# A change to a kernel

A Trainium2 kernel in raw Bass. Each change is traced through the code before it is run; then its result is given, and at the end why.

## The inputs

From the reference program:

~~~python
D_MODEL = 1024
BATCH = 1
SEQ = 512
DEPTH = 1
DEC_BATCH = 8
DEC_SEQ = 4
PAST_LEN = 256
PAGE_SIZE = 128
HEAD_DIM = 64
H_A = 4
DSA_PAIRS = ((128, 1), (512, 4), (2048, 16))
H_B_GROUP = 2
H_B = H_B_GROUP * len(DSA_PAIRS)
H_C = 6
W_A = H_A * HEAD_DIM
W_B = H_B * HEAD_DIM
W_C = H_C * HEAD_DIM
N_BRANCH = 3
MLSTM_CHUNK = 64
FORGET_BIAS = 3.0
MOBA_BLOCK = 256
MOBA_TOPK = 3
MOBA_QCHUNK = 64
REL_BUCKETS = 32
REL_MAX_DIST = 2048
D_FF = ((8 * D_MODEL + 3 * 256 - 1) // (3 * 256)) * 256
SPLIT_SIZES = (W_A, W_A, W_A, W_A, H_A, H_A, W_B, W_B, W_B, W_C, W_C, W_C, N_BRANCH * D_MODEL)
N_IN = sum(SPLIT_SIZES)
SPLIT_IDX = [int(i) for i in np.cumsum(SPLIT_SIZES)[:-1]]
EPS = 1e-6
kernel_name = 'hybrid_mlstm_dilated_moba_decoder_step'
~~~

The reference program's inputs, by name, type and shape:

~~~text
x_prompt: float32 [1, 512, 1024]
x_sample: float32 [8, 4, 1024]
state_mlstm_C: float32 [1, 8, 4, 64, 64]
state_mlstm_n: float32 [1, 8, 4, 64]
state_mlstm_m: float32 [1, 8, 4]
cache_dsa_kv1: float32 [1, 8, 128, 2, 2, 64]
cache_dsa_kv2: float32 [1, 8, 256, 2, 2, 64]
cache_dsa_kv3: float32 [1, 8, 256, 2, 2, 64]
cache_moba_k: float32 [1, 20, 128, 6, 64]
cache_moba_v: float32 [1, 20, 128, 6, 64]
page_table: int32 [8, 2]
norm_mix: float32 [1, 1024]
w_in: float32 [1, 1024, 6408]
b_if: float32 [1, 8]
mlstm_gain: float32 [1, 256]
rel_bias: float32 [32, 12]
w_br_a: float32 [1, 256, 1024]
w_br_b: float32 [1, 384, 1024]
w_br_c: float32 [1, 384, 1024]
w_out: float32 [1, 1024, 1024]
norm_ffn: float32 [1, 1024]
w_gate_up: float32 [1, 1024, 5632]
w_down: float32 [1, 2816, 1024]
norm_final: float32 [1024]
~~~

## The kernel

This version passes the check below. Parts that the changes do not touch are left out, as marked.

~~~python
from contextlib import ExitStack
import numpy as np
import concourse.bass as bass
from concourse import mybir
ALU = mybir.AluOpType
ACT = mybir.ActivationFunctionType
AXX = mybir.AxisListType.X
F32 = mybir.dt.float32
F32R = mybir.dt.float32r
P = 128
D = 1024
KD = D // P
TP, NB, TB = 512, 8, 4
TS = NB * TB
T = TP + TS
HALF = (256, T - 256)
NT = TP // P
HD = 64
# ... lines 19 to 27 left out
HEADS = 12
# ... lines 29 to 53 left out
C_ID, C_CM, C_SM, C_BM, C_NM = 0, 128, 256, 288, 296
# ... lines 55 to 79 left out
class Steps:
    def __init__(self, eng, sem):
        self.eng, self.sem, self.n = eng, sem, 0
    def do(self, ins):
        ins.then_inc(self.sem, 1)
        self.n += 1
        return self.n
    def sync(self):
        self.eng.wait_ge(self.sem, self.n)
    def then(self, ins):
        self.do(ins)
        self.sync()
class Side:
    END = 1e9
    def __init__(self, *programs):
        self.programs = [[next(p, self.END), p] for p in programs]
    def until(self, time):
        while True:
            first = min(self.programs, key=lambda p: p[0])
            if first[0] > time:
                return
            first[0] = next(first[1], self.END)
def build(nc, I, O, X):
    with ExitStack() as ctx:
# ... lines 104 to 108 left out
        def sem(name):
            if name not in sems:
                sems[name] = ctx.enter_context(nc.semaphore(name))
            return sems[name]
        class Map:
            def __init__(self, at, size=None):
                self.at = at
                self.end = top - 64 if size is None else at + size
            def __call__(self, name, shape, dt=F32):
                n = 4 * int(np.prod(shape[1:]))
                assert self.at + n <= self.end, (name, self.at, n, self.end)
                t = nc.alloc_sbuf_tensor_at(name, shape, dt, offset=self.at)
                self.at += n + (-n % 64)
                return t
        keep = Map(low)
        con = keep("con", [P, C_W])
        ident = con[:, C_ID:C_ID + P]
# ... lines 126 to 139 left out
        sq_at = keep.at
        sq = keep("sq", [P, 2, T])
        region = keep.at
        TB4 = 4 * T
        a_q = region
        a_g0 = a_q + 8 * TB4
        a_k = a_g0 + 13824
        a_v = a_k + 8 * TB4
        a_a = a_v + 15360
        a_b = a_a + 14720
        a_s = a_b + 12288
        qT = Map(a_q)("qT", [P, 8, T])
# ... lines 152 to 214 left out
        m = Map(a_q + 5 * TB4, 3 * TB4)
        scan = m("scan", [HA, 2, T])
        Vb = m("Vb", [TS, NB, HD + 1])
        m = Map(a_k + 5 * TB4, 3 * TB4)
        kws = m("kws", [TS, HA * HD])
# ... lines 220 to 232 stand in the diff
        nb4 = m("nb4", [P, 3, TB])
        mx4 = m("mx4", [P, 4])
        dn4 = m("dn4", [P, 4])
        m = Map(a_v)
# ... lines 237 to 246 left out
        acc = ctx.enter_context(nc.psum_tensor("acc", [P, 8, 512], F32))
# ... lines 248 to 263 left out
        def gates(j):
            for g in range(3):
                for n in range(2):
                    info[len(blocks) + n] = ("gate", j, 2 * g + n)
                add_load([(0, 0, rows(w_in, 0, KD, N_GATE + g * D + 2 * j * P, 256))], KD)
# ... lines 269 to 290 left out
        for n, (parts, _) in enumerate(loads):
# ... lines 292 to 296 left out
        holder, before = {}, {}
# ... lines 298 to 334 left out
        def load_weights(sp, n):
            parts, ncol = loads[n]
# ... lines 337 to 349 left out
        def split_lo(dve, w):
# ... lines 351 to 356 left out
            nc.vector.tensor_tensor(split_block(w_lo, w), raw_block(w), split_block(w_hi, w).bitcast(F32),
                                    ALU.subtract).then_inc(w_lo_done, 1)
        def products(pe, side, w, x_hi, x_lo, kx=0, part=None, late=False):
# ... lines 360 to 410 left out
        def store_tok(pool, t):
            pool.wait_ge(sem("tok_done"), 2 * t + 2)
            prompt, sample = token_place(t)
# ... lines 414 to 416 left out
            if name[1] == "b":
# ... lines 418 to 423 left out
                pool.dma_start(dst, sample).then_inc(done, 16)
            else:
# ... lines 426 to 429 left out
                pool.dma_start(dst, sample).then_inc(done, 16)
# ... lines 431 to 438 left out
        for u, (i, heads) in enumerate(units):
            off, mine = 0, []
            for h in heads:
                k0 = 0
                mine.append(len(segs))
                segs.append((u, i, h, k0, off))
                off += P * (i + 1 - k0)
            unit_segs.append(mine)
            widths.append(off)
# ... lines 448 to 454 stand in the diff
        def scores_in(u):
# ... lines 456 to 467 left out
        NC4 = (1, 2, 2, 2, 2, 2)
        Q_ORDER = (1, 3, 0, 4, 2, 5)
# ... lines 470 to 475 stand in the diff
            ring_count.append((ring_count[n - 4] if n >= 4 else 0) + (16 if q < 3 else 256))
# ... lines 477 to 488 left out
        def y_made(n):
            return strided(qT[:, n, 0:TP]) if n in (3, 4) else y_part(qT, n)
# ... lines 491 to 493 left out
        def x_pair(b):
            return (xT[:, 2 * (b % 4):2 * (b % 4) + 2, HB * (b // 4):HB * (b // 4 + 1)],
                    acc[:, b, :].rearrange("p (k n) -> p k n", n=HB))
        A_OFF = (0, 512, 896, 1152)
        SET = {name: n + 1 for n, name in enumerate(("ones", "eps", "one", "zp_even", "zp_odd", "ssx", "va", "qpa", "ha",
                                                     "qpad", "qs", "s4"))}
        with nc.Block() as blk:
            @blk.sync
            def _(sp):
                def beside():
# ... lines 504 to 521 left out
                    for n, time in enumerate(when):
                        yield T_SA + time
# ... lines 524 to 526 left out
                            sp.wait_ge(sem("new4"), 2)
                            sp.wait_ge(sem("v_stored"), 32 * 6)
# ... lines 529 to 535 stand in the diff
                        if q < 3:
                            c = NB * LW[q] // P
                            src = caches[q].rearrange("o b (c p) s h d -> p (o b c) s (h d)", p=P)
                            sp.dma_start(ring[n % 4][:, 0:c, :], src[:, :, s, :]).then_inc(ring_in[n % 4], 16)
                        else:
                            cache = I["cache_moba_k"] if what == "k" else I["cache_moba_v"]
                            for m, page in enumerate(pages):
                                src = cache[0, bass.ds(page, 1)].rearrange("o p h d -> p (o h d)")
                                sp.dma_start(ring[n % 4][:, m, :], src[:, P * (q - 3):P * (q - 2)]).then_inc(ring_in[n % 4], 16)
                    for g in range(3):
                        yield 66 + 4 * g
                        n = LW[g]
                        sp.dma_start(o_skv[g][0, :, 0:n - TB].rearrange("b w s h d -> b (w s h d)"),
                                     caches[g][0, :, TB:n].rearrange("b w s h d -> b (w s h d)")).then_inc(sem("moved_up"), 16)
                side = Side(beside())
# ... lines 551 to 583 left out
            def _(pool):
                st = Steps(pool, sem("pool_step"))
                def set_to(ap, value, name):
                    nc.gpsimd.memset(ap, value).then_inc(sem("pool_set"), 1)
                    pool.wait_ge(sem("pool_set"), SET[name])
# ... lines 589 to 605 left out
                pool.dma_start(X["tab"][:, 0:HEADS * REV].rearrange("o (h u) -> (o h) u", u=REV), tab[:, 0:REV]).then_inc(sem("tab_out"), 16)
# ... lines 607 to 619 left out
                def factors():
# ... lines 621 to 623 left out
                    for s in range(2):
                        at = 2 * 2 * NT * P * s
                        pool.dma_start(st_row[:, s, 0, :], bass.AP(X["st"].tensor, at, [[P, 2 * NT], [1, P]])).then_inc(sem("f_moved"), 16)
# ... lines 627 to 631 left out
                    pool.dma_start(bass.AP(X["F"].tensor, 0, [[P, 2 * NT], [1, P]]), F_exp[:, 0, :]).then_inc(sem("f_moved"), 16)
# ... lines 633 to 636 left out
                    for j in range(2):
                        pool.dma_start(F_all[HD * j:HD * (j + 1), :, :],
                                       bass.AP(X["F"].tensor, TP * j, [[0, HD], [2 * TP, 2], [1, TP]])).then_inc(sem("f_moved"), 16)
# ... lines 640 to 655 left out
                bias_tiles(TTf[:, :, :], HEADS * REV + P - 1, FAR_U).then_inc(sem("ttb_in"), 16)
# ... lines 657 to 663 left out
                bias_tiles(TTc[:, :, :], 6 * REV + P - 1, REV).then_inc(sem("ttc_in"), 16)
                for t in tb[4:]:
# ... lines 666 to 672 stand in the diff
                pool.wait_ge(sem("o_mm"), ND + len(segs))
                set_to(S4[0:HD, 0, 0:P], NEG, "s4")
                for head in range(HEADS):
                    half, q = divmod(head // 2, 3)
                    w = P * NC4[head // 2]
                    r0 = HD * half + TS * (head % 2)
                    src = bass.AP(X["rev"].tensor, REV * head + TP - 1 - w,
                                  [[4 * REV_W, NB], [REV_W - 1, TB], [1, w + TB]])
                    pool.dma_start(S4[r0:r0 + TS, q, 2 * P - w:2 * P + TB], src).then_inc(sem("mask_in"), 16)
                for k in range(KD):
                    for c in (1, 2):
                        pool.wait_ge(sem("gated"), 3 * k + c + 1)
                        st.then(nc.gpsimd.tensor_tensor(mt[:, 0, :], mt[:, 0, :], gated_part(k, c), ALU.add))
                    nc.gpsimd.nop().then_inc(sem("mg_done"), 1)
# ... lines 687 to 693 left out
            def _(pe):
                def rstd_rows():
                    yield 1.3
                    pe.wait_ge(sem("pool_set"), SET["ssx"])
                    pe.wait_ge(sem("xt_dve"), 6)
                    pe.wait_ge(sem("xt_act"), 2)
                    for i in range(NT + 1):
                        n = P if i < NT else TS
                        pe.wait_ge(sem("diag_done"), i + 1)
                        out = acc[:, 6, P * i:P * i + n] if i < NT else acc[:, 7, 64:64 + TS]
                        nc.tensor.matmul(out, ones[0:n, :], diag[0:n, i, 0:n], start=True, stop=True).then_inc(sem("rstd_mm"), 1)
                def bias_rows():
                    yield 2.1
                    pe.wait_ge(sem("oh_in"), 48)
                    pe.wait_ge(sem("rstd_done"), 2)
                    nc.tensor.matmul(acc[0:HEADS, 4, 0:512], rb[:, :], oh[:, 0:512], start=True, stop=True)
                    nc.tensor.matmul(acc[0:HEADS, 5, 0:REV - 512], rb[:, :], oh[:, 512:REV],
                                     start=True, stop=True).then_inc(sem("tab_mm"), 1)
                def turn():
                    for t, w in enumerate(turns):
                        yield w + 1 + 5 / 16
                        pe.wait_ge(acc_ev, sum_at[w] + 2)
                        if t >= 1:
                            pe.wait_ge(sem("tok_done"), 2 * t)
                        src = turned_from(t)
                        for i in range(NT):
                            ins = nc.tensor.transpose(acc[:, 2, P * i:P * (i + 1)], src[:, P * i:P * (i + 1)], ident)
                        ins.then_inc(sem("tok_tr"), 1)
                        yield w + 1 + 11 / 16
                        pe.wait_ge(sem("tok_done"), 2 * t + 1)
                        nc.tensor.transpose(acc[0:TS, 2, 0:P], src[:, TP:T], ident).then_inc(sem("tok_tr"), 1)
                def mlstm():
# ... lines 726 to 734 left out
                    nc.tensor.transpose(acc[0:TS, 3, 44:48], tails[:, TS:2 * TS], ident[0:HA, 0:HA]).then_inc(sem("bytok_tr"), 1)
                    for h in range(HA):
                        p = par(h)
                        for i in range(NT):
# ... lines 739 to 746 left out
                            nc.tensor.matmul(acc[:, 3 + u % 3, 0:TP - P * i], zp[:, h % 2, P * i:P * (i + 1)],
                                             qT[:, h // 2, P * i:TP], start=True, stop=True).then_inc(sem("a_s"), 1)
# ... lines 749 to 818 left out
                def dilated():
# ... lines 820 to 865 left out
                    nc.tensor.transpose(acc[0:32, 6, 0:P], stat[:, :, :, :, :].rearrange("p s k j i -> p (s k j i)"),
                                        ident).then_inc(sem("st_tr"), 1)
# ... lines 868 to 900 left out
                def attention():
                    for u in range(NU + 3):
                        if u < NU:
                            yield unit_time(u, 0)
                            scores(unit_segs[u][0])
                        if 3 <= u:
                            yield unit_time(u, 0.25)
                            outputs(unit_segs[u - 3][0])
                        if 2 <= u < NU + 2:
                            yield unit_time(u, 0.75)
                            turn_p(unit_segs[u - 2][0])
                def sample():
                    yield T_SA + 0.7
                    pe.wait_ge(sem("q4"), 1)
                    pe.wait_ge(sem("tok_done"), 2 * len(turns))
                    for q in range(6):
                        lo, c = HD * (q // 3), TS * (q % 3)
# ... lines 918 to 949 stand in the diff
                    for half in range(2):
                        ins = nc.tensor.matmul(acc[:, 6 + half, 0:HALF[half]], ones[:, :], two(ssq, half), start=True, stop=True)
                    ins.then_inc(sem("ssq_mm"), 1)
                def sample_outputs():
                    yield T_SA + T_P
                    pe.wait_ge(sem("p4"), 1)
                    for c in range(6):
                        ins = nc.tensor.transpose(acc[:, 3 + c // 4, P * (c % 4):P * (c % 4 + 1)],
                                                  S4[:, c // 2, P * (c % 2):P * (c % 2 + 1)], ident)
# ... lines 959 to 987 stand in the diff
                    for k in ks:
                        ins = nc.tensor.transpose(x_bank(k, i // 2)[:, P * (i % 2):P * (i % 2 + 1)],
                                                  x_tok[:, i, P * k:P * (k + 1)], ident)
# ... lines 991 to 994 left out
                nc.tensor.transpose(acc[:, 7, 0:26], vrow[:, :], ident[0:26, 0:26]).then_inc(sem("v_tr"), 1)
# ... lines 996 to 1007 left out
                side = Side(rstd_rows(), bias_rows(), turn(), mlstm(), dilated(), attention(), sample(), sample_outputs(), second_norm())
# ... lines 1009 to 1048 left out
                for i in range(NT + 1):
                    n = out_rows(i)
                    nc.tensor.matmul(acc[0:n, 7, i:i + 1], ssq[:, P * i:P * i + n], ones[:, 0:1], start=i == 0, stop=False,
                                     skip_group_check=True)
# ... lines 1053 to 1071 left out
            def _(act):
                a = Steps(act, sem("act_step"))
                def rstd_rows():
                    yield 0.1
                    act.wait_ge(sem("h_lo_done"), KD + 4)
                    for b in (4, 5):
                        nc.scalar.copy(*x_pair(b)).then_inc(sem("xt_act"), 1)
                    squares(3), squares(NT)
                    nc.scalar.activation(ssx[:, :], ssx[:, :], ACT.Sqrt, bias=eps[:, :], scale=1.0 / D).then_inc(sem("std_done"), 1)
                    yield 1.3
                    act.wait_ge(sem("rstd_mm"), NT + 1)
                    nc.scalar.copy(rstd[:, 0:TP], acc[:, 6, :]).then_inc(sem("rstd_done"), 1)
                    nc.scalar.copy(rstd[:, TP:T], acc[:, 7, 64:64 + TS]).then_inc(sem("rstd_done"), 1)
                def turn():
                    yield 4
                    act.wait_ge(sem("pool_set"), SET["va"])
# ... lines 1088 to 1107 left out
                def mlstm():
# ... lines 1109 to 1129 left out
                            act.wait_ge(sem("pool_set"), SET["zp_odd"])
                            if h >= 2:
                                act.wait_ge(sem("a_s"), NT * (h - 1))
# ... lines 1133 to 1160 left out
                def dilated():
                    def queries_of(u):
                        act.wait_ge(sem("a_s"), HA * NT)
# ... lines 1164 to 1178 left out
                    for u in range(ND + 1):
                        if u >= 1:
# ... lines 1181 to 1185 left out
                            nc.scalar.copy(PTs[:, (u - 1) % 2, 0:w], acc[:, 6, 0:w]).then_inc(sem("pt_ev"), 1)
# ... lines 1187 to 1198 left out
                    nc.scalar.copy(st_T[:, :], acc[0:32, 6, 0:P]).then_inc(sem("st_ev"), 1)
# ... lines 1200 to 1202 left out
                def one_head(u):
# ... lines 1204 to 1212 left out
                    nc.scalar.copy(zp[p:p + HD, j, 0:3 * P].rearrange("p (t n) -> p t n", n=P),
                                   qT[p:p + HD, t:t + 3, P * i:P * (i + 1)]).then_inc(sem("zp_in"), 1)
                def turned(n):
# ... lines 1216 to 1222 left out
                    nc.scalar.copy(PTs[:, n % 2, 0:w], acc[:, 6, 0:w]).then_inc(sem("pt_ev"), 1)
                def attention():
                    yield T_BLK - 0.2
                    one_head(0)
                    for u in range(NU + 3):
                        if 3 <= u:
                            yield unit_time(u, 0.1)
                            turned(unit_segs[u - 3][0])
                        if u < NU:
                            if u % 3 == 2 and u + 1 < NU:
                                yield unit_time(u, 0.3)
                                one_head(u + 1)
                            yield unit_time(u, 0.6)
                            exps(u)
                def gates():
                    for w in range(n_proj, n_merge):
                        if info[w][0] == "gate":
                            _, j, r = info[w]
                            yield w + 1.3
# ... lines 1242 to 1254 stand in the diff
                        act.wait_ge(sem("mx4"), 1)
# ... lines 1256 to 1266 stand in the diff
                            act.wait_ge(sem("y4"), 2)
                        nc.scalar.copy(y_part(y_hi, n), y_made(n)).then_inc(sem("y_hi_done"), 1)
# ... lines 1269 to 1281 left out
                def feed():
# ... lines 1283 to 1287 left out
                    for w in range(n_wout, n_gu):
# ... lines 1289 to 1295 left out
                        else:
                            k = 2 * j + r - 2
                            act.wait_ge(sem("s_done"), k + 1)
                            nc.scalar.copy(s_hi[:, k, :], gx[:, r - 2, :]).then_inc(sem("s_hi_done"), 1)
# ... lines 1300 to 1321 left out
                act.wait_ge(sem("pool_set"), SET["one"])
                nc.scalar.activation(spare[:, :], one[:, :], ACT.Sqrt)
                act.wait_ge(sem("v_tr"), 1)
                nc.scalar.copy(vecs[:, :], acc[:, 7, 0:26]).then_inc(sem("vecs_done"), 1)
                act.wait_ge(sem("pool_set"), SET["ssx"])
# ... lines 1327 to 1329 left out
                x_hi(0)
                act.wait_ge(sem("xs_tr"), 1)
# ... lines 1332 to 1338 stand in the diff
                        split_hi(act, w + 1)
                side.until(n_all + 2)
# ... lines 1341 to 1351 left out
            def _(dve):
                v = Steps(dve, sem("dve_step"))
                def evac(w, half):
# ... lines 1355 to 1405 left out
                    elif w < n_merge:
                        k = info[w][1]
                        g, n = gs[(k // 2) % 2], k % 2
                        for c in ((0,) if half == 0 else (1, 2)):
# ... lines 1410 to 1414 left out
                            for hf in range(2):
                                idx, src, ready = summed(w, 2 * c + hf)
                                dve.wait_ge(mm_done, ready)
                                nc.vector.scalar_tensor_tensor(two(gated_part(k, c), hf), two(g[:, 2 * c + n, :], hf), 1.0, src,
                                                               ALU.add, ALU.mult).then_inc(acc_ev, 1)
                            dve.wait_ge(acc_ev, summed(w, 2 * c + 1)[0] + 1)
                            nc.vector.nop().then_inc(sem("gated"), 1)
                    elif w < n_wout:
# ... lines 1423 to 1425 left out
                        nc.vector.tensor_tensor(two(xT[:, k, :], half), src, two(xT[:, k, :], half), ALU.add).then_inc(acc_ev, 1)
# ... lines 1427 to 1466 left out
                def feed():
                    for k in range(KF):
                        yield n_wout + 4 * (k // 2) + 3 + k % 2 + 0.26
                        dve.wait_ge(sem("s_hi_done"), k + 1)
                        nc.vector.tensor_tensor(s_lo[:, k, :], gx[:, k % 2, :], s_hi[:, k, :].bitcast(F32),
                                                ALU.subtract).then_inc(sem("s_lo_done"), 1)
                def merge():
                    for i, n in enumerate(Y_PART):
                        yield T_SA + T_P + len(pv) * D_PV + (0.12, 0.12, 0.2, 0.2, 0.21, 0.4, 0.5, 0.6, 0.9)[i]
                        dve.wait_ge(sem("y_hi_done"), i + 1)
                        nc.vector.tensor_tensor(y_part(y_lo, n), y_made(n), y_part(y_hi, n).bitcast(F32),
                                                ALU.subtract).then_inc(sem("y_lo_done"), 1)
                    for w in range(n_proj, n_merge):
                        if info[w][0] == "br":
                            k = info[w][1]
                            yield w + 1 + (0.35 if w + 1 < n_merge else 0.1)
                            dve.wait_ge(sem("mg_hi_done"), k + 1)
                            nc.vector.scalar_tensor_tensor(mg_lo[:, k, :], mt[:, 0, :], 0.5, mg_hi[:, k, :].bitcast(F32),
                                                           ALU.mult, ALU.subtract).then_inc(sem("mg_lo_done"), 1)
                def rstd_rows():
                    yield 0.5
                    dve.wait_ge(sem("std_done"), 1)
                    v.then(nc.vector.reciprocal(ssx[:, :], ssx[:, :]))
                    for i in range(NT + 1):
                        nc.vector.tensor_scalar(diag[:, i, :], ident, ssx[:, i:i + 1], None, ALU.mult).then_inc(sem("diag_done"), 1)
                    dve.wait_ge(sem("rstd_done"), 2)
                def bias_rows():
                    yield 2.54
                    dve.wait_ge(sem("tab_mm"), 1)
                    nc.vector.tensor_tensor(tab[:, 0:512], acc[0:HEADS, 4, 0:512], bmask[:, 0:512], ALU.add).then_inc(sem("tab_ev"), 1)
                    nc.vector.tensor_tensor(tab[:, 512:REV], acc[0:HEADS, 5, 0:REV - 512], bmask[:, 512:REV],
                                            ALU.add).then_inc(sem("tab_ev"), 1)
                    nc.vector.tensor_tensor(tab[:, REV:REV + P], acc[0:HEADS, 4, 3:512:NT], bmask[:, 3:512:NT], ALU.add).then_inc(sem("tab_ev"), 1)
                    nc.vector.memset(tab[:, REV + P:REV + FAR_U], NEG).then_inc(sem("tab_ev"), 1)
                def mlstm():
# ... lines 1502 to 1578 left out
                            dve.wait_ge(sem("a_s"), u + 1)
# ... lines 1580 to 1584 left out
                    dve.wait_ge(sem("pool_set"), SET["qpa"])
                    for h in range(HA):
                        p = par(h)
                        at = QpA[p:p + HD, h // 2, 0, 0:1]
# ... lines 1589 to 1620 left out
                    dve.wait_ge(sem("pool_set"), SET["ha"])
# ... lines 1622 to 1662 left out
                def dilated():
# ... lines 1664 to 1693 left out
                def factors():
# ... lines 1695 to 1713 left out
                    for n in range(3):
# ... lines 1715 to 1718 left out
                        nc.vector.tensor_tensor(qT[:, 2 + n, 0:TP], qT[:, 2 + n, 0:TP], F_all[:, min(n, 1), :], ALU.mult).then_inc(sem("f_dve"), 1)
                def biased(u):
# ... lines 1721 to 1731 left out
                    nc.vector.tensor_tensor(scores_in(u)[:, off:off + w], acc[:, 3 + n % 3, 0:w],
                                            bias_of(h, c0, w), ALU.add).then_inc(sem("s_used"), 1)
# ... lines 1734 to 1743 left out
                def collect(n):
# ... lines 1745 to 1747 left out
                    nc.vector.tensor_copy(qT[p:p + HD, 2 + h // 2, P * i:P * (i + 1)], acc[p:p + HD, 7, 0:P]).then_inc(sem("o_ev"), 1)
                def attention():
                    for u in range(NU + 3):
                        if u < NU:
                            yield unit_time(u, 0.3)
                            biased(u)
                        if 3 <= u:
                            yield unit_time(u, 0.5)
                            collect(unit_segs[u - 3][0])
                        if 1 <= u < NU + 1:
                            yield unit_time(u, 0.6)
                            normal(u - 1)
                def sample():
# ... lines 1761 to 1763 left out
                    nc.vector.tensor_copy(vn[:, :], v_tok[0:TS, NT, :]).then_inc(sem("new4"), 1)
                    yield T_SA + 0.4
                    dve.wait_ge(sem("pool_set"), SET["qs"])
                    for h in range(2):
                        p = HD * h
                        v.do(nc.vector.tensor_copy(Qs[p:p + HD, :, TS * h:TS * (h + 1)], qT[p:p + HD, 2:8, TP:T]))
# ... lines 1770 to 1806 stand in the diff
                    v.then(nc.vector.tensor_scalar(mx4[:, 0:3], mx4[:, 0:3], -1.0, None, ALU.mult))
                    nc.vector.nop().then_inc(sem("mx4"), 1)
                    yield T_SA + T_SM + 0.7
                    dve.wait_ge(sem("e4"), 3)
                    v.then(nc.vector.tensor_reduce(dn4[0:HD, 3:4], dn4[0:HD, 0:3], AXX, ALU.add))
                    v.then(nc.vector.tensor_copy(dn4[0:HD, 0:3], dn4[0:HD, 3:4].broadcast_to([HD, 3])))
                    v.then(nc.vector.reciprocal(dn4[:, 0:3], dn4[:, 0:3]))
                    nc.vector.tensor_tensor(S4[:, :, :], S4[:, :, :], dn4[:, 0:3].unsqueeze(2).broadcast_to([P, 3, 2 * P + TS]),
                                            ALU.mult).then_inc(sem("p4"), 1)
                def sample_collect():
                    yield T_SA + T_P + 0.03
                    dve.wait_ge(sem("pt4"), 1)
                    nc.vector.tensor_copy(PTn[:, :, :].rearrange("p g n -> p (g n)"), acc[0:TS, 5, 0:3 * P]).then_inc(sem("ptn_ev"), 1)
                    for j, (q, c) in enumerate(pv):
                        yield T_SA + T_P + 0.05 + (j - 1) * D_PV
                        half, g = divmod(q, 3)
                        if j >= 2:
# ... lines 1824 to 1830 stand in the diff
                    yield T_SA + T_P + 0.15 + len(pv) * D_PV
# ... lines 1832 to 1840 stand in the diff
                        dve.wait_ge(sem("h_hi_done"), KD * half + 2 * (k // 2) + 2)
                        sl = slice(HB * half, HB * (half + 1))
                        nc.vector.scalar_tensor_tensor(h_lo[:, k, sl], x_bank(k, half), vecs[:, k:k + 1],
                                                       h_hi[:, k, sl].bitcast(F32), ALU.mult, ALU.subtract).then_inc(sem("h_lo_done"), 1)
# ... lines 1845 to 1855 left out
                nc.vector.tensor_tensor(h_lo[:, :, TP:T], xg[:, :, :], h_hi[:, :, TP:T].bitcast(F32),
                                        ALU.subtract).then_inc(sem("xs_lo"), 1)
                x_kept(2)
                x_kept(3)
                x_lo(1)
# ... lines 1861 to 1867 stand in the diff
                        split_lo(dve, w + 1)
                    side.until(w + 0.5)
                    evac(w, 0)
                    side.until(w + 1)
# ... lines 1872 to 1907 left out
~~~

## The check

Each version is built for the chip and then run in the instruction-level simulator with its race detector on. The run must end, and the outputs must be finite and agree with the reference within bounds. A version can fail by a data race, a semaphore race, a deadlock, NaN or inf, wrong values, a read of memory that it has not written, or a refusal by the build. The simulator fills memory that was never written with NaN and refuses most reads of bytes that still belong to an earlier tile.

## Change 1, to the kernel above

~~~diff
--- before.py
+++ after.py
@@ -220,13 +220,17 @@
         hsq = m("hsq", [P, (NT + 1) * HA, HD])
         zp = Map(sq_at)("zp", [P, 2, TP])
         m = Map(a_b, 12288)
-        Qpad = m("Qpad", [P, 2, NB, P])
+        Qpad = m("Qpad", [P, 2, NB, P], F32R)
         vn = m("vn", [TS, HEADS * HD])
         kTn = m("kTn", [P, 6, TS])
         Qs = Map(a_k + 6 * TB4, 2 * TB4)("Qs", [P, 6, 2 * TS])
         ring = [Map(a_v)("ring0", [P, 16, P]), Map(a_v + 8192)("ring1", [P, 16, P]),
                 Map(a_v + 16384)("ring2", [P, 16, P]), Map(a_s)("ring3", [P, 16, P])]
-        KTs = Map(a_s + 8192, 2048)("KTs", [P, 2, 256])
+        Ppad = Map(a_b)("Ppad", [P, 2, NB, P])
+        KTs = [Map(a_a + 9216, 4096)("KTs0", [P, 2, 512], F32R), Map(sq_at, 4096)("KTs1", [P, 2, 512], F32R)]
+        low_s = Map(a_k + 6 * TB4)("low_s", [P, 3, 2 * P])
+        o_smp = Map(a_k + 6 * TB4)("o_smp", [HD, 6, P])
+        new_s = Map(a_k + 6 * TB4 + 3072)("new_s", [P, 3, TS])
         m = Map(a_s + 10240)
         S4 = m("S4", [P, 3, 2 * P + TS])
         PTn = m("PTn", [TS, 3, P])
@@ -448,7 +452,7 @@
         T_DIL, T_BLK = 18, 27
         T_ML, T_MS = 8, 12
         T_SA, T_F = 33, 29.35
-        T_QK, D_QK = 1.3, 0.042
+        T_QK, D_QK = 1.3, 0.09
         T_SM, T_P, D_PV = 3.4, 4.6, 0.05
         def unit_time(u, part):
             return T_BLK + (u + part) / 4
@@ -470,6 +474,11 @@
         V_ORDER = (3, 0, 1, 4, 2, 5)
         ring_order = [("k", q) for q in Q_ORDER] + [("v", q) for q in V_ORDER]
         pv = [(3, 0), (0, 0), (3, 1), (1, 0), (4, 0), (1, 1), (4, 1), (2, 0), (5, 0), (2, 1), (5, 1)]
+        k_steps = [(m, range(b, b + 4 // NC4[q])) for m, q in enumerate(Q_ORDER) for b in range(0, NB, 4 // NC4[q])]
+        k_ends = [max(n for n, step in enumerate(k_steps) if step[0] == m) + 1 for m in range(6)]
+        K_BANK = (2, 6, 7)
+        def scores4(q):
+            return acc[:, 3 + q % 3, 2 * P * (q // 3):2 * P * (q // 3 + 1)]
         ring_in = [sem(f"ring_in{i}") for i in range(4)]
         ring_count = []
         for n, (_, q) in enumerate(ring_order):
@@ -529,7 +538,7 @@
                         else:
                             was, qq = ring_order[n - 4]
                             if was == "k":
-                                sp.wait_ge(sem("kt_tr"), NB * (n - 3))
+                                sp.wait_ge(sem("kt_tr"), k_ends[n - 4])
                             else:
                                 sp.wait_ge(sem("pv_mm"), pv.index((qq, NC4[qq] - 1)) + 1)
                         s = "kv".index(what)
@@ -666,7 +675,7 @@
                     store_tok(pool, t)
                 factors()
                 pool.wait_ge(sem("f_dve"), 5)
-                set_to(Qpad[:, :, :, :], 0.0, "qpad")
+                set_to(Qpad[:, :, :, :].bitcast(F32), 0.0, "qpad")
                 pool.wait_ge(sem("s_used"), ND + len(segs))
                 pool.wait_ge(sem("new4"), 2)
                 set_to(Qs[:, :, :], 0.0, "qs")
@@ -918,32 +927,35 @@
                         ins = nc.tensor.matmul(acc[lo:lo + HD, 2, c:c + TS], Qs[:, q, :], kTn[:, q, :], start=True, stop=True)
                     ins.then_inc(sem("new_mm"), 1)
                     def turn_k(n):
-                        m, b = divmod(n, NB)
+                        m, batches = k_steps[n]
                         q = Q_ORDER[m]
-                        if n >= 2:
-                            pe.wait_ge(sem("kt_ev"), n - 1)
+                        if n >= 3:
+                            pe.wait_ge(sem("kt_ev"), n - 2)
                         tiles, done, count = ring_tiles("k", q)
                         pe.wait_ge(done, count)
-                        for c in range(NC4[q]):
-                            ins = nc.tensor.transpose(acc[:, 6 + n % 2, P * c:P * (c + 1)], tiles[:, NC4[q] * b + c, :], ident)
+                        for c in range(4):
+                            ins = nc.tensor.transpose(acc[:, K_BANK[n % 3], P * c:P * (c + 1)], tiles[:, NC4[q] * batches[0] + c, :], ident)
                         ins.then_inc(sem("kt_tr"), 1)
-                    yield T_SA + T_QK
+                    yield T_SA + T_QK - 0.05
                     pe.wait_ge(sem("o_ev"), 2 * ND + len(segs))
                     pe.wait_ge(sem("s_used"), ND + len(segs))
+                    pe.wait_ge(sem("new_ev"), 1)
                     turn_k(0)
-                    for n in range(6 * NB):
-                        m, b = divmod(n, NB)
+                    turn_k(1)
+                    for n, (m, batches) in enumerate(k_steps):
                         q = Q_ORDER[m]
                         yield T_SA + T_QK + n * D_QK
-                        if n + 1 < 6 * NB:
-                            turn_k(n + 1)
+                        if n + 2 < len(k_steps):
+                            turn_k(n + 2)
                         pe.wait_ge(sem("kt_ev"), n + 1)
-                        if b == 0:
+                        if batches[0] == 0:
                             pe.wait_ge(sem("qpad_done"), m + 1)
                         w = P * NC4[q]
-                        nc.tensor.matmul(acc[:, 3 + q % 3, 2 * P - w:2 * P], Qpad[:, q // 3, b, :], KTs[:, n % 2, 0:w],
-                                         start=b == 0 and q % 3 not in [o % 3 for o in Q_ORDER[:m]],
-                                         stop=b == NB - 1 and q % 3 not in [o % 3 for o in Q_ORDER[m + 1:]]).then_inc(sem("qk4"), 1)
+                        for i, b in enumerate(batches):
+                            for c in range(2):
+                                ins = nc.tensor.matmul(scores4(q)[:, 2 * P - w:2 * P], Qpad[:, m % 2, b, :], KTs[n % 2][:, c, w * i:w * (i + 1)],
+                                                       start=b == 0 and c == 0, stop=b == NB - 1 and c == 1, skip_group_check=True)
+                        ins.then_inc(sem("qk4"), 1)
                 def second_norm():
                     yield n_wout + 0.6
                     pe.wait_ge(sem("ssq2_done"), KD)
@@ -959,29 +971,30 @@
                     for g in range(3):
                         ins = nc.tensor.transpose(acc[0:TS, 5, P * g:P * (g + 1)], S4[:, g, 2 * P:2 * P + TS], ident)
                     ins.then_inc(sem("pt4"), 1)
-                    yield T_SA + T_P + 0.05
-                    pe.wait_ge(sem("ptn_ev"), 1)
-                    pe.wait_ge(sem("kt_ev"), 6 * NB)
-                    for q in range(6):
-                        half, g = divmod(q, 3)
-                        nc.tensor.matmul(acc[HD * half:HD * (half + 1), 7, P * g:P * (g + 1)], PTn[:, g, HD * half:HD * (half + 1)],
-                                         vn[:, P * q:P * (q + 1)], start=g == 0, stop=False, skip_group_check=True)
+                    pe.wait_ge(sem("kt_ev"), len(k_steps))
+                    def out4(q):
+                        return acc[:, 7 - q // 4, P * (q % 4):P * (q % 4 + 1)]
                     for j, (q, c) in enumerate(pv):
                         tiles, done, count = ring_tiles("v", q)
-                        half, g = divmod(q, 3)
                         for b in range(NB):
                             if b % 4 == 0:
                                 yield T_SA + T_P + 0.06 + (j + b / NB) * D_PV
                             if b == 0:
                                 pe.wait_ge(done, count)
                                 pe.wait_ge(sem("pp_done"), j + 1)
-                            ins = nc.tensor.matmul(acc[:, 7, P * g:P * (g + 1)], Qpad[:, half, b, :], tiles[:, NC4[q] * b + c, :],
-                                                   start=False, stop=j == len(pv) - 1 and b == NB - 1, skip_group_check=True)
+                            ins = nc.tensor.matmul(out4(q), Ppad[:, j % 2, b, :], tiles[:, NC4[q] * b + c, :],
+                                                   start=b == 0 and j in (0, 4), stop=False, skip_group_check=True)
                         ins.then_inc(sem("pv_mm"), 1)
+                    pe.wait_ge(sem("ptn_ev"), 1)
+                    for q in range(6):
+                        half, g = divmod(q, 3)
+                        ins = nc.tensor.matmul(out4(q)[0:HD], PTn[:, g, HD * half:HD * (half + 1)], vn[:, P * q:P * (q + 1)],
+                                               start=False, stop=q in (3, 5), skip_group_check=True)
+                    ins.then_inc(sem("pv_mm"), 1)
                     yield T_SA + T_P + 0.1 + len(pv) * D_PV
-                    pe.wait_ge(sem("ob_ev"), 1)
-                    for g in range(3):
-                        ins = nc.tensor.transpose(acc[:, 3, P * g:P * (g + 1)], S4[:, g, 0:P], ident)
+                    pe.wait_ge(sem("ob_ev"), 2)
+                    for q in range(6):
+                        ins = nc.tensor.transpose(acc[:, 3, HD * q:HD * (q + 1)], o_smp[:, q, :], ident[0:HD, 0:HD])
                     ins.then_inc(sem("ob_tr"), 1)
                 def x_turned(i, ks):
                     pe.wait_ge(sem(f"x_in{i}"), 16)
@@ -1242,13 +1255,22 @@
                             act.wait_ge(acc_ev, sum_at[w] + 2)
                             nc.scalar.activation(gs[j % 2][:, r, :], gs[j % 2][:, r, :], ACT.Tanh, scale=0.5).then_inc(sem("g_tanh"), 1)
                 def sample():
-                    for n in range(6 * NB):
-                        yield T_SA + T_QK + (n - 0.5) * D_QK
+                    yield T_SA + 0.75
+                    act.wait_ge(sem("new_mm"), 1)
+                    nc.scalar.copy(new_s[:, :, :], acc[:, 2, 0:3 * TS].rearrange("p (g n) -> p g n", n=TS)).then_inc(sem("new_ev"), 1)
+                    for n in range(len(k_steps)):
+                        yield T_SA + T_QK + (n - 1.8) * D_QK
                         act.wait_ge(sem("kt_tr"), n + 1)
                         if n >= 2:
                             act.wait_ge(sem("qk4"), n - 1)
-                        w = P * NC4[Q_ORDER[n // NB]]
-                        nc.scalar.copy(KTs[:, n % 2, 0:w], acc[:, 6 + n % 2, 0:w]).then_inc(sem("kt_ev"), 1)
+                        nc.scalar.copy(KTs[n % 2][:, 0, :], acc[:, K_BANK[n % 3], :]).then_inc(sem("kt_hi"), 1)
+                def sample_low():
+                    for g in range(3):
+                        yield T_SA + T_QK + (k_ends[(2, 3, 5)[g]] + 0.6) * D_QK
+                        act.wait_ge(sem("qk4"), k_ends[(2, 3, 5)[g]])
+                        c = P if g == 0 else 0
+                        nc.scalar.copy(low_s[0:HD, g, c:2 * P], scores4(g)[HD:P, c:2 * P]).then_inc(sem("low_ev"), 1)
+                        nc.scalar.copy(low_s[HD:P, g, :], scores4(3 + g)[0:HD]).then_inc(sem("low_ev"), 1)
                 def sample_softmax():
                     for g in range(3):
                         yield T_SA + T_SM + 0.45 + 0.05 * g
@@ -1256,11 +1278,12 @@
                         nc.scalar.activation(S4[:, g, :], S4[:, g, :], ACT.Exp, bias=mx4[:, g:g + 1],
                                              accum_out=dn4[:, g:g + 1]).then_inc(sem("e4"), 1)
                     yield T_SA + T_P + 0.08 + len(pv) * D_PV
-                    act.wait_ge(sem("pv_mm"), len(pv))
-                    nc.scalar.copy(S4[:, :, 0:P], acc[:, 7, 0:3 * P].rearrange("p (g n) -> p g n", n=P)).then_inc(sem("ob_ev"), 1)
+                    act.wait_ge(sem("pv_mm"), len(pv) + 1)
+                    nc.scalar.copy(o_smp[:, 0:4, :], acc[0:HD, 7, :].rearrange("p (q n) -> p q n", n=P)).then_inc(sem("ob_ev"), 1)
+                    nc.scalar.copy(o_smp[:, 4:6, :], acc[0:HD, 6, 0:2 * P].rearrange("p (q n) -> p q n", n=P)).then_inc(sem("ob_ev"), 1)
                 def merge():
                     yield T_SA + T_P + 0.09 + len(pv) * D_PV
-                    act.wait_ge(sem("pv_mm"), len(pv))
+                    act.wait_ge(sem("pv_mm"), len(pv) + 1)
                     for n in Y_PART:
                         if n == Y_LAST:
                             yield T_SA + T_P + 0.2 + len(pv) * D_PV
@@ -1332,7 +1355,7 @@
                 nc.scalar.copy(xT[:, :, TP:T], acc[:, 7, 0:KD * TS].rearrange("p (k n) -> p k n", n=TS)).then_inc(sem("xs_ev"), 1)
                 squares(1), squares(2)
                 x_hi(1)
-                side = Side(rstd_rows(), turn(), mlstm(), dilated(), attention(), gates(), sample(), sample_softmax(), merge(), feed())
+                side = Side(rstd_rows(), turn(), mlstm(), dilated(), attention(), gates(), sample(), sample_low(), sample_softmax(), merge(), feed())
                 for w in range(n_all):
                     side.until(w + 0.05)
                     if w + 1 < n_all:
@@ -1770,37 +1793,64 @@
                     v.sync()
                     nc.vector.nop().then_inc(sem("q4"), 1)
                     yield T_SA + T_SM - 0.4
-                    dve.wait_ge(sem("new_mm"), 1)
+                    dve.wait_ge(sem("new_ev"), 1)
                     dve.wait_ge(sem("mask_in"), 16 * HEADS)
                     dve.wait_ge(sem("masks_in"), 16)
                     new = S4[:, :, 2 * P:2 * P + TS]
                     v.then(nc.vector.tensor_copy(nb4[:, :, :], S4[:, :, 2 * P:2 * P + TB]))
-                    v.then(nc.vector.tensor_tensor(new, acc[:, 2, 0:3 * TS].rearrange("p (g n) -> p g n", n=TS),
+                    v.then(nc.vector.tensor_tensor(new, new_s[:, :, :],
                                                    con[:, C_NM:C_NM + TS].unsqueeze(1).broadcast_to([P, 3, TS]), ALU.add))
                     v.then(nc.vector.tensor_tensor(new.rearrange("p g (b t) -> p g b t", t=TB), new.rearrange("p g (b t) -> p g b t", t=TB),
                                                    nb4[:, :, :].unsqueeze(2).broadcast_to([P, 3, NB, TB]), ALU.add))
                 def queries():
                     for m, q in enumerate(Q_ORDER):
-                        yield T_SA + 0.5 + (0.02 * m if m < 2 else m * NB * D_QK + 0.1)
-                        half = q // 3
+                        yield T_SA + 0.5 + (0.02 * m if m < 2 else T_QK - 0.5 + (k_ends[m - 2] + 0.1) * D_QK)
                         if m == 0:
                             dve.wait_ge(sem("pool_set"), SET["qpad"])
                         if m >= 2:
-                            dve.wait_ge(sem("qk4"), NB * (m - 1))
+                            dve.wait_ge(sem("qk4"), k_ends[m - 2])
+                        parts = []
                         for h in range(2):
                             p = HD * h
-                            c = HD * half + TS * h
-                            at = Qpad[p:p + HD, half, 0, c:c + 1]
-                            v.do(nc.vector.tensor_copy(
-                                bass.AP(at.tensor, at.offset, [at.ap[0], [P + TB, NB], [1, TB]]),
-                                qT[p:p + HD, 2 + q, TP:T].rearrange("p (b t) -> p b t", t=TB)))
+                            for c in (0, HD):
+                                at = Qpad[p:p + HD, m % 2, 0, c + TS * h:c + TS * h + 1]
+                                parts.append(bass.AP(at.tensor, at.offset, [at.ap[0], [P + TB, NB], [1, TB]]))
+                            q_new = qT[p:p + HD, 2 + q, TP:T].rearrange("p (b t) -> p b t", t=TB)
+                            v.do(nc.vector.tensor_copy(parts[2 * h], q_new))
+                        v.sync()
+                        for h in range(2):
+                            p = HD * h
+                            q_new = qT[p:p + HD, 2 + q, TP:T].rearrange("p (b t) -> p b t", t=TB)
+                            v.do(nc.vector.tensor_tensor(parts[2 * h + 1], q_new, parts[2 * h].bitcast(F32), ALU.subtract))
                         v.sync()
                         nc.vector.nop().then_inc(sem("qpad_done"), 1)
+                def keys_low():
+                    for n in range(len(k_steps)):
+                        yield T_SA + T_QK + (n - 1.2) * D_QK
+                        dve.wait_ge(sem("kt_hi"), n + 1)
+                        nc.vector.tensor_tensor(KTs[n % 2][:, 1, :], acc[:, K_BANK[n % 3], :], KTs[n % 2][:, 0, :].bitcast(F32),
+                                                ALU.subtract).then_inc(sem("kt_ev"), 1)
+                def sums(g):
+                    dve.wait_ge(sem("low_ev"), 2 * g + 2)
+                    if g == 0:
+                        dve.wait_ge(sem("mask_in"), 16 * HEADS)
+                        dve.wait_ge(sem("pool_set"), SET["s4"])
+                    c = P if g == 0 else 0
+                    first, second = S4[0:HD, g, c:2 * P], S4[HD:P, g, 0:2 * P]
+                    v.do(nc.vector.tensor_tensor(first, scores4(g)[0:HD, c:2 * P], first, ALU.add))
+                    v.then(nc.vector.tensor_tensor(second, scores4(3 + g)[HD:P], second, ALU.add))
+                    if g == 0:
+                        v.do(nc.vector.tensor_tensor(first, low_s[0:HD, g, c:2 * P], first, ALU.add))
+                        v.then(nc.vector.tensor_tensor(second, low_s[HD:P, g, :], second, ALU.add))
+                    else:
+                        v.then(nc.vector.tensor_tensor(S4[:, g, 0:2 * P], low_s[:, g, :], S4[:, g, 0:2 * P], ALU.add))
+                def sample_sums():
+                    for g in range(2):
+                        yield T_SA + T_QK + (k_ends[(2, 3)[g]] + 1.3) * D_QK
+                        sums(g)
                 def sample_softmax():
                     yield T_SA + T_SM
-                    dve.wait_ge(sem("qk4"), 6 * NB)
-                    dve.wait_ge(sem("pool_set"), SET["s4"])
-                    v.then(nc.vector.tensor_tensor(S4[:, :, 0:2 * P], acc[:, 3:6, 0:2 * P], S4[:, :, 0:2 * P], ALU.add))
+                    sums(2)
                     v.then(nc.vector.tensor_reduce(mx4[:, 0:3], S4[:, :, :], AXX, ALU.max))
                     v.then(nc.vector.tensor_reduce(mx4[0:HD, 3:4], mx4[0:HD, 0:3], AXX, ALU.max))
                     v.then(nc.vector.tensor_copy(mx4[0:HD, 0:3], mx4[0:HD, 3:4].broadcast_to([HD, 3])))
@@ -1824,7 +1874,7 @@
                             dve.wait_ge(sem("pv_mm"), j - 1)
                         t = 2 * g + 2 - NC4[q] + c
                         src = acc[:, 3 + t // 4, P * (t % 4) + HD * half:P * (t % 4) + HD * (half + 1)]
-                        at = Qpad[:, half, 0, HD * half:HD * half + 1]
+                        at = Ppad[:, j % 2, 0, 0:1]
                         nc.vector.tensor_copy(bass.AP(at.tensor, at.offset, [at.ap[0], [TS, 2], [P + TB, NB], [1, TB]]),
                                               src.rearrange("p (h b t) -> p h b t", h=2, t=TB)).then_inc(sem("pp_done"), 1)
                 def sample_back():
@@ -1832,9 +1882,8 @@
                     dve.wait_ge(sem("ob_tr"), 1)
                     for h in range(2):
                         p = HD * h
-                        src = acc[p:p + HD, 3, 0:3 * P].rearrange("p (g f h n) -> p h f g n", f=2, h=2, n=TS)[:, h]
-                        nc.vector.tensor_copy(qT[p:p + HD, 2:8, TP:T].rearrange("p (f g) n -> p f g n", f=2), src
-                                              ).then_inc(sem("y4"), 1)
+                        src = acc[p:p + HD, 3, 0:3 * P].rearrange("p (q h n) -> p h q n", h=2, n=TS)[:, h]
+                        nc.vector.tensor_copy(qT[p:p + HD, 2:8, TP:T], src).then_inc(sem("y4"), 1)
                 dve.wait_ge(sem("vecs_done"), 1)
                 def x_lo(half):
                     for k in range(KD):
@@ -1861,7 +1910,7 @@
                 split_lo(dve, 1)
                 x_kept(6)
                 x_kept(7)
-                side = Side(rstd_rows(), bias_rows(), mlstm(), dilated(), factors(), attention(), sample(), queries(), sample_softmax(), sample_collect(), sample_back(), merge(), feed())
+                side = Side(rstd_rows(), bias_rows(), mlstm(), dilated(), factors(), attention(), sample(), queries(), keys_low(), sample_sums(), sample_softmax(), sample_collect(), sample_back(), merge(), feed())
                 for w in range(n_all):
                     side.until(w + 0.25)
                     if 1 <= w < n_all - 1:
~~~

### Trace

1. Hunks in order.
   - Buffers: `Qpad` becomes F32R. `Ppad` is put on the same bytes at `a_b`. `KTs` becomes two 4096-byte F32R buffers, at `a_a + 9216` and `sq_at`. `low_s`, `o_smp` and `new_s` go on `a_k + 6 * TB4`.
   - Tables: `k_steps`, `k_ends`, `K_BANK = (2, 6, 7)`, `scores4` in banks 3 to 5; `D_QK` 0.09.
   - SP: ring reuse waits on `k_ends`. Pool: the memset of `Qpad` goes through F32.
   - PE: key turning by four tiles, hi/lo products, outputs of PV in banks 7 and 6, new-token products last, six output transposes.
   - ACT: `new_ev`, `kt_hi`, `sample_low`, `ob_ev` twice. DVE: `queries`, `keys_low`, `sums`, `Ppad` writes, `sample_back`.

2. Counts. `NC4 = (1,2,2,2,2,2)` with `Q_ORDER = (1,3,0,4,2,5)` gives 4, 4, 2, 4, 4, 4 steps, 22 in all, and `k_ends` = 4, 8, 10, 14, 18, 22. For q=1, step 1 has batches 2 and 3 and reads tiles 4 to 7. For q=0, step 9 has batches 4 to 7 and tiles 4 to 7. The product slices `w * i` then cover 512 columns either way. SP frees key slot n-4 at `kt_tr` = `k_ends[n - 4]`, the number of steps through that tensor. The counts agree.

3. Key pipeline: can a bank or a `KTs` buffer be overwritten early?
   - PE `turn_k(3)` reuses bank 2 and waits `kt_ev` 1. That increment now comes from DVE, which waited `kt_hi` 1, so both readers of bank 2 are done.
   - ACT step 2 overwrites `KTs[0]` after `qk4` 1, the product of step 0. DVE's low half follows through `kt_hi`.
   - Step 21 waits `qk4` 20, which covers step 19. ACT and DVE never read one key bank at once.
   - Bank 2 also held the new-token scores: `turn_k(0)` waits `new_ev` 1, after ACT copied them. Banks 6 and 7 are guarded by `o_ev`.

4. Does this lock up? For step n, PE turns at index n-2 (in units of `D_QK`), ACT copies at n-1.8, DVE subtracts at n-1.2, PE multiplies at n. Each wait looks to an earlier index.
   - The first trips differ: ACT steps 0 and 1 and DVE step 0 stand at 34.138, 34.228 and 34.192, before PE's 34.25. In that gap PE needs only weights split for w=34 and the evacuation of w=33, which printed loop times put earlier. No cycle appears among the printed lines.
   - `queries` for m=3 stands at 8.1 and waits `qk4` 8; step 8 needs only `qpad_done` 3, given at 4.1. For m=5 the wait is 14 at 14.1, while step 18 needs it. These close too.
   - `sample_low` g=0 at 10.6 follows ACT copy 12, which needs `qk4` 11; product 10 needs `qpad_done` 4, given at 8.1. DVE `sums(0)` stands at 11.3. For g=2, 22.6 is 3.334, before `T_SM` 3.4.

5. `Qpad` contents. Per partition half, the hi query goes to column 32h+4b+t of block b and the lo query to that plus 64; positions are the same for each m, so zeros elsewhere survive. `v.sync()` separates the hi write from the subtraction that reads it. Both SBUF inputs begin on partition p. The buffer m%2 is rewritten only after `qk4` reached `k_ends[m - 2]`.

6. Score accumulation. Two tensors share a bank, for example q=3 and q=0 in bank 3. The second one's start clears the bank's bits. The Trainium skill's PSUM page says bits and not data are cleared, and that a group still open would lose its sum. Here q=3 ended at step 7 before q=0 starts at step 8, so its data stays. Output rows 0 to 63 are hi queries against K, 64 to 127 lo queries.

7. Summing. ACT takes rows 64 to 127 of `scores4(g)` to `low_s[0:HD]` and rows 0 to 63 of `scores4(3 + g)` to `low_s[HD:P]`; DVE adds the other two halves into `S4`. All four quarters are used once. For g=0 only columns 128 to 255 exist in the first half, and `c = P` respects that; Pool's NEG fills the rest. Is bank 3 still written while read? After `qk4` 10 PE goes on to bank 4. DVE waits `low_ev` 2, after ACT's reads. `mask_in` and `s4` are awaited inside `sums(0)`, moved ahead with the first use. What `masks_in` loads is in left-out lines; its printed wait precedes the read of `con` at `C_NM`.

8. Aliases at `a_k + 6 * TB4`. `Qs` takes 1536 bytes, `low_s` 3072, `new_s` 3072 to 3456, inside 4352. `low_s` is written after `qk4` 10, long after `new_mm` read `Qs`. `o_smp` is written after `pv_mm` 12, which follows `pp_done` and so DVE's last `low_s` read. `KTs0` begins where `ring2` ends (`a_a + 9216`) and ends at 13312 of 14720; its older tenants are in left-out lines. `KTs1` lies on `zp`, whose readers precede `kt_tr` 2 on PE.

9. `Ppad` has no memset. Are its zeros real? It is written at columns 32h+4b+t, both h, all partitions, which covers every hi position of `Qpad`. Columns 0 to 63 elsewhere are still the zeros of the `Qpad` memset, on the same bytes. Columns 64 to 127 hold leftover lo queries, finite, and spoil only output rows 64 to 127; ACT copies `acc[0:HD, 7, :]` and `acc[0:HD, 6, ...]` alone. The zeros were written under another tensor name, but both names are plain fixed addresses, so the simulator's fill by byte finds them written.

10. PV. Starts occur at j=0 (q=3, bank 7) and j=4 (q=4, bank 6), the first use of each bank; q=0, 1, 2 and 5 then find clear bits and overwrite. Chunk (3,1) at j=2 adds. Buffer j%2 is rewritten after `pv_mm` j-1, the use by j-2. The new-token products come last, onto set bits, rows 0 to 63, after `ptn_ev`. `kt_ev` 22 frees banks 6 and 7.

11. Output. Transposing `o_smp[:, q, :]` (64 by 128) gives 128 by 64 at column 64q; `sample_back` picks h on partitions 64h, shape 64 by 6 by 32, matching `qT[p, 2:8, TP:T]`. Both `ob_ev` increments are awaited, and `y4` still reaches 2.

12. Legality. The F32R operands meet only F32R ones (`Qpad`, `KTs`), `Ppad` meets F32 ring tiles. The one unusual producer is the memset through `bitcast(F32)`; a builder rule about rounded producers could object. The Trainium skill does not say.

13. Weighing: no certain fault was found. The riskiest access is the unzeroed `Ppad`, closed by the `Qpad` memset on the same bytes together with `acc[0:HD, 7, :]`. Remaining doubt lies in hidden tenants of `a_a + 9216`, hidden uses of bank 2, and the F32 memset of an F32R operand. The forecast is a pass.

Verdict before the run: it passes the check (chance of passing: 69 in 100).

### Result

The version read memory that it had not written, or went out of bounds.

~~~text
RuntimeError: Attempt to read data for sbuf tensor Ppad_135 (id: 93) accessed memory that's potentially conflicting with
  - Qpad_127 (line 120, 
~~~

## Trying a fix

The message, cut after "(line 120,", refuses a read of `Ppad_135` (id 93) because some of its bytes still belong to `Qpad_127`. The change sets this off with `Ppad = Map(a_b)(...)` and no fill under that name. Each `pp_done` copy writes only 2 * 8 * 4 = 64 of the 1024 words per partition in buffer `j % 2`, but the PV products read all 128 columns of each block. The zeros and leftover lo queries there were written as `Qpad`. A repair can write all of `Ppad` after the last key product and before the first copy. A Pool memset there keeps the F32 and F32R tensors apart, whereas a bitcast view would add an F32 copy into an F32R operand. The other new aliases are read only where they were written.

~~~diff
--- before.py
+++ after.py
@@ -506,5 +506,5 @@
         A_OFF = (0, 512, 896, 1152)
         SET = {name: n + 1 for n, name in enumerate(("ones", "eps", "one", "zp_even", "zp_odd", "ssx", "va", "qpa", "ha",
-                                                     "qpad", "qs", "s4"))}
+                                                     "qpad", "qs", "s4", "ppad"))}
         with nc.Block() as blk:
             @blk.sync
@@ -689,4 +689,6 @@
                                   [[4 * REV_W, NB], [REV_W - 1, TB], [1, w + TB]])
                     pool.dma_start(S4[r0:r0 + TS, q, 2 * P - w:2 * P + TB], src).then_inc(sem("mask_in"), 16)
+                pool.wait_ge(sem("qk4"), len(k_steps))
+                set_to(Ppad[:, :, :, :], 0.0, "ppad")
                 for k in range(KD):
                     for c in (1, 2):
@@ -1868,4 +1870,5 @@
                     dve.wait_ge(sem("pt4"), 1)
                     nc.vector.tensor_copy(PTn[:, :, :].rearrange("p g n -> p (g n)"), acc[0:TS, 5, 0:3 * P]).then_inc(sem("ptn_ev"), 1)
+                    dve.wait_ge(sem("pool_set"), SET["ppad"])
                     for j, (q, c) in enumerate(pv):
                         yield T_SA + T_P + 0.05 + (j - 1) * D_PV
~~~

The memset writes every byte of both buffers as `Ppad`, so the PV reads find no `Qpad` bytes. It waits for `qk4` 22, after all `Qpad` readers and the DVE writes before them, and DVE waits for count 13 before its first copy. The mask DMAs are issued first and `gated` comes later, so no cycle shows. No space is added. The remaining risk is a later fault in the outputs or the left-out tenants. Chance of passing: 77 in 100.

The patched version passed the check.

The pass confirms that giving every byte of `Ppad` a write under its own name ends the refusal and that the outputs then agree; the patched version was not run on a chip. The added waits order the fill itself and hold Pool until `qk4` 22, and DVE's first `Ppad` copy until the fill ends. By the printed code the fill changes no value that reaches the outputs: it writes zeros over zeros, over leftovers whose output rows are dropped, and over hi queries that the `pp_done` copies would overwrite before the products read them, so the patch only quiets the check. No part of the change is given up, and the printed code shows no other place to mend.

## Why change 1 failed

The stated check decides the case: it refuses most reads under one tensor's name that meet bytes that still belong to an earlier one, and the message shows that it refuses this read of `Ppad`. Before the change the PV products read `Qpad` itself, whose memset had filled every column under that name.

By the code, only the checker objects. Columns 0 to 63 hold the right data and real zeros, and lo queries reach only output rows that the `acc[0:HD, ...]` copies drop.

The trace in hindsight. Step 9 went wrong. It reached the right access and found that `Ppad` has no memset, then closed the question with "so the simulator's fill by byte finds them written". That weighs only the NaN fill. The check as stated also refuses most reads of bytes that still belong to an earlier tile, and `Qpad` and `Ppad` are separate allocations at `a_b`. Setting the 8 columns per block of the DVE write beside the 128 of `Ppad[:, j % 2, b, :]` would have shown the gap.

Step 9's arithmetic about zeros and discarded rows holds; it answers what the bytes contain, not whether the read is accepted. Step 13 repeats the error by calling the access closed by the `Qpad` memset. Its doubt about the F32 memset of an F32R operand is not what failed: the patched version keeps that memset and passed. The counts in steps 2 to 4 and 10 recount correctly.

To carry over. When a change gives old bytes a second tensor name, compare the columns written under the new name with the columns its readers take. Under this check, zeros left by the old name do not count as written, even where their values would be right.
